# A change to a kernel

A Trainium2 kernel in Tile for eight cores. Each change is traced through the code before it is run; then its result is given, and at the end why.

## The inputs

From the reference program:

~~~python
D_MODEL = 1024
BATCH = 1
SEQ = 1024
DEPTH = 1
MEM_LEN = 256
EPS = 1e-6
SB_HEADS = 16
SB_HEAD_DIM = 64
SB_WIDTH = SB_HEADS * SB_HEAD_DIM
SB_BLOCK = 128
SSD_EXPAND = 2
SSD_INNER = SSD_EXPAND * D_MODEL
SSD_HEAD_DIM = 64
SSD_HEADS = SSD_INNER // SSD_HEAD_DIM
SSD_GROUPS = 4
SSD_HEADS_PER_GROUP = SSD_HEADS // SSD_GROUPS
SSD_STATE = 128
SSD_CONV = 4
SSD_CHUNK = 128
SSD_CONV_DIM = SSD_INNER + 2 * SSD_GROUPS * SSD_STATE
MEM_HEADS = 4
MEM_HEAD_DIM = 256
MEM_WIDTH = MEM_HEADS * MEM_HEAD_DIM
N_BRANCHES = 3
D_FF = 4 * D_MODEL
IN_SIZES = (3 * SB_WIDTH, SSD_INNER, SSD_CONV_DIM, SSD_HEADS, MEM_WIDTH, N_BRANCHES * D_MODEL)
D_IN_PROJ = int(sum(IN_SIZES))
SPLIT_POINTS = tuple(int(v) for v in np.cumsum(IN_SIZES)[:-1])
kernel_name = "hybrid_gated_stickbreak_ssd_memxattn_block"
_drawn_inputs = setup_float32
def setup_float32(seed: int = 0) -> dict:
    key = jax.random.key(0)
    ks = jax.random.split(key, 24)
    nrm = jax.random.normal
    f32 = jnp.float32
    def gain(k, n):
        return 1.0 + 0.05 * nrm(k, (DEPTH, n), f32)
    dt0 = jnp.exp(jax.random.uniform(ks[6], (DEPTH, SSD_HEADS), f32, minval=np.log(1e-3), maxval=np.log(1e-1)))
    dt_bias = dt0 + jnp.log(-jnp.expm1(-dt0))
    return {
        "x": nrm(ks[0], (BATCH, SEQ, D_MODEL), f32),
        "mem": nrm(ks[1], (BATCH, MEM_LEN, D_MODEL), f32),
        "norm_mix_pre": gain(ks[2], D_MODEL),
        "w_in": nrm(ks[3], (DEPTH, D_MODEL, D_IN_PROJ), f32) * D_MODEL ** -0.5,
        "conv_w": nrm(ks[4], (DEPTH, SSD_CONV, SSD_CONV_DIM), f32) * SSD_CONV ** -0.5,
        "conv_b": 0.02 * nrm(ks[5], (DEPTH, SSD_CONV_DIM), f32),
        "dt_bias": dt_bias,
        "a_log": jnp.log(jax.random.uniform(ks[7], (DEPTH, SSD_HEADS), f32, minval=1.0, maxval=16.0)),
        "d_skip": 1.0 + 0.1 * nrm(ks[8], (DEPTH, SSD_HEADS), f32),
        "ssd_norm": gain(ks[9], SSD_INNER),
        "norm_mem": gain(ks[10], D_MODEL),
        "w_mem_kv": nrm(ks[11], (DEPTH, D_MODEL, 2 * MEM_WIDTH), f32) * D_MODEL ** -0.5,
        "w_sb_out": nrm(ks[12], (DEPTH, SB_WIDTH, D_MODEL), f32) * SB_WIDTH ** -0.5,
        "w_ssd_out": nrm(ks[13], (DEPTH, SSD_INNER, D_MODEL), f32) * SSD_INNER ** -0.5,
        "w_mem_out": nrm(ks[14], (DEPTH, MEM_WIDTH, D_MODEL), f32) * MEM_WIDTH ** -0.5,
        "w_o": nrm(ks[15], (DEPTH, D_MODEL, D_MODEL), f32) * D_MODEL ** -0.5,
        "norm_mix_post": gain(ks[16], D_MODEL),
        "norm_mlp_pre": gain(ks[17], D_MODEL),
        "w_up": nrm(ks[18], (DEPTH, D_MODEL, D_FF), f32) * D_MODEL ** -0.5,
        "w_down": nrm(ks[19], (DEPTH, D_FF, D_MODEL), f32) * D_FF ** -0.5,
        "norm_mlp_post": gain(ks[20], D_MODEL),
    }
def setup_float32(seed=0):
    import zlib
    import numpy as np
    out = dict(_drawn_inputs(seed))
    spreads = {}
    factors = {'conv_b': 16.615, 'norm_mem': 8.0, 'd_skip': 7.632, 'ssd_norm': 8.0}
    for name, (base, spread) in spreads.items():
        noise = np.random.default_rng([zlib.crc32(name.encode()), seed]).standard_normal(out[name].shape)
        drawn = base * np.exp(spread * noise) if base else spread * noise
        out[name] = __import__('jax').numpy.asarray(drawn.astype(out[name].dtype))
    for name, factor in factors.items():
        out[name] = (out[name] * factor).astype(out[name].dtype)
    return out
def setup_inputs():
    return {k: jnp.asarray(v).astype(jnp.bfloat16) for k, v in setup_float32(0).items()}
~~~

## The kernel

This version passes the check below. Parts that the changes do not touch are left out, as marked.

~~~python
import contextlib
import concourse.bass as bass
from concourse import mybir
from concourse.replica_groups import get_cc_xor_peer_info
BF = mybir.dt.bfloat16
F32 = mybir.dt.float32
AF = mybir.ActivationFunctionType
OP = mybir.AluOpType
AX = mybir.AxisListType
EPS = 1e-6
ALL = [list(range(8))]
def input_shard_spec():
    return {}
def kernel(tc, ins, outs):
    nc = tc.nc
    out = outs[0]
    x = ins["x"][0]
    w_in = ins["w_in"][0].rearrange("(k p) c -> p k c", p=128)
    w_kv = ins["w_mem_kv"][0].rearrange("(k p) c -> p k c", p=128)
    w_sb = ins["w_sb_out"][0].rearrange("(k p) c -> p k c", p=128)
    w_ssd = ins["w_ssd_out"][0].rearrange("(k p) c -> p k c", p=128)
    w_mo = ins["w_mem_out"][0].rearrange("(k p) c -> p k c", p=128)
    w_o = ins["w_o"][0].rearrange("(k p) c -> p k c", p=128)
    w_up = ins["w_up"][0].rearrange("(k p) c -> p k c", p=128)
    w_down = ins["w_down"][0].rearrange("(k p) c -> p k c", p=128)
    pid = nc.sync.partition_id()
    gid = pid // 2
    par = pid % 2
    V, S, G, T = nc.vector, nc.scalar, nc.gpsimd, nc.tensor
    def mm(o, lhsT, rhs, start, stop):
        return T.matmul(o, lhsT, rhs, start=start, stop=stop, skip_group_check=True)
    with tc.sbuf_pool(name="cst", bufs=1) as cst, tc.sbuf_pool(name="act", bufs=1) as act, tc.sbuf_pool(name="tmp", bufs=2) as tmp, \
            tc.sbuf_pool(name="wbig", bufs=8) as wbig, tc.psum_pool(name="ps", bufs=3) as psp, tc.psum_pool(name="pz", bufs=4) as pzp, \
            tc.psum_pool(name="pa", bufs=1) as pap, nc.allow_low_precision(reason="bf16 activations"), \
            nc.allow_non_contiguous_dma(reason="slices"), contextlib.ExitStack() as est:
        def bank(dt=F32, pool=None):
            if pool is None:
                if mode[0] == 2:
                    mode[1] += 1
                    pool = pzp if mode[1] % 7 % 2 else psp
                else:
                    pool = (psp, pzp)[mode[0]]
            return pool.tile([128, 512] if dt == F32 else [128, 1024], dt, tag="b", name="b" + stg[0])
        mode = [2, 0]
        exs = contextlib.ExitStack()
        stg = ["0"]
        s2tag = dict(mem0="A", pr="A", mem1="B", prT="B", qT="C", cbm="C", br1="C", br2="D", kT="D", kTb="N", bt="D", mgT="B", h1b="E",
                     ysb="F", u2="F", carry0="G", bcm="E", sbr="J", carry1="H", fo="H", carry2="L", carry3="M", ymT="I", qa="J", qr="K")
        def s2(name, shape=(128, 1024), dt=BF):
            return act.tile(list(shape), dt, name=name, tag=s2tag[name])
        def wslot(cols, name):
            return wbig.tile([128, 8, cols], BF, name=name, tag="w")
        def wload(w, c0, cols, off, src=None):
            return nc.sync.dma_start(out=w[:, :, c0:c0 + cols], in_=(src if src is not None else w_in)[:, :, bass.ds(off, cols)])
        prow = cst.tile([40, 128], BF, name="prow")
        xh = {}
        def xload(h):
            xh[h] = wbig.tile([128, 4, 1024], BF, name=f"xh{h}", tag="w")
            for t in range(4):
                nc.sync.dma_start(out=xh[h][:, t, :], in_=x[(4 * h + t) * 128:(4 * h + t + 1) * 128, :])
        xload(1)
        nc.sync.dma_start(out=prow[0:8, :], in_=ins["norm_mix_pre"][0].rearrange("(r c) -> r c", c=128))
        nc.sync.dma_start(out=prow[8:16, :], in_=ins["norm_mem"][0].rearrange("(r c) -> r c", c=128))
        nc.sync.dma_start(out=prow[16:24, :], in_=ins["norm_mlp_pre"][0].rearrange("(r c) -> r c", c=128))
        nc.sync.dma_start(out=prow[24:40, :], in_=ins["ssd_norm"][0].rearrange("(r c) -> r c", c=128))
        wqk = wslot(384, "wqk")
        wload(wqk, 128, 128, 1024 + pid * 128)
        wload(wqk, 0, 128, pid * 128)
        xload(0)
        wv = wslot(388, "wvdz")
        wload(wv, 0, 128, 2048 + pid * 128)
# ... lines 72 to 74 left out
        crow = cst.tile([15, 128], BF, name="crow")
        cw = ins["conv_w"][0]
        cb = ins["conv_b"]
        for i, off in ((2, 2048 + gid * 128 + par * 512), (0, pid * 256), (1, pid * 256 + 128)):
            nc.sync.dma_start(out=crow[4 * i:4 * i + 4, :], in_=cw[:, bass.ds(off, 128)])
            nc.sync.dma_start(out=crow[12 + i:13 + i, :], in_=cb[:, bass.ds(off, 128)])
        wq, wk, wmq = wqk[:, :, 0:128], wqk[:, :, 128:256], wqk[:, :, 256:384]
        dtb = cst.tile([128, 4], BF, name="dtb")
        nc.sync.dma_start(out=dtb[:], in_=ins["dt_bias"][0, bass.ds(pid * 4, 4)].partition_broadcast(128))
        alg = cst.tile([128, 4], BF, name="alg")
        nc.sync.dma_start(out=alg[:], in_=ins["a_log"][0, bass.ds(pid * 4, 4)].partition_broadcast(128))
        me = []
        for t in range(2):
            mi = s2(f"mem{t}")
            nc.sync.dma_start(out=mi[:], in_=ins["mem"][0, t * 128:(t + 1) * 128, :])
            me.append(mi)
        wkk = wslot(256, "wkk")
        wload(wkk, 0, 128, pid * 128, w_kv)
# ... lines 93 to 98 left out
        dsk = cst.tile([128, 4], BF, name="dsk")
        nc.sync.dma_start(out=dsk[:], in_=ins["d_skip"][0, bass.ds(pid * 4, 4)].partition_broadcast(128))
        xo = act.tile([128, 1024], BF, name="xo")
        nc.sync.dma_start(out=xo[:], in_=x[bass.ds(pid * 128, 128), :])
        gpost = cst.tile([128, 1024], BF, name="gpost")
        gmlp = cst.tile([128, 1024], BF, name="gmlp")
        nc.sync.dma_start(out=gpost[:], in_=ins["norm_mix_post"][0].partition_broadcast(128))
        V.tensor_scalar(gpost[:], gpost[:], 0.5, None, op0=OP.mult)
        nc.sync.dma_start(out=gmlp[:], in_=ins["norm_mlp_post"][0].partition_broadcast(128))
        def a2a(dst, src):
            with tc.collective(replica_groups=ALL, shared_outs=[dst], sems=1) as cc:
                cc.remote_dma_broadcast_einops(dst, src, remote_sem=cc.sems[0], rearrange="R p S f -> S p R f")
                cc.wait_inc(cc.sems[0], 16, acquire=[dst])
        chunks = {}
        def big(key, src, shape, tag=None):
            w = act.tile(shape, BF, name="wchunk_" + tag, tag=tag) if tag else wbig.tile(shape, BF, name="wchunk", tag="w")
            hk = shape[1] // 4
            for i in range(4):
                nc.sync.dma_start(out=w[:, i * hk:(i + 1) * hk, :], in_=src[:, i * hk:(i + 1) * hk, :])
            chunks[key] = w
        ident = cst.tile([128, 128], BF, name="ident")
        V.memset(ident[:], 1.0)
        tri = cst.tile([128, 128], BF, name="tri")
        V.memset(tri[:], 1.0)
        tril = cst.tile([128, 128], BF, name="tril")
        V.memset(tril[:], 1.0)
        ones = cst.tile([128, 128], BF, name="ones")
        V.memset(ones[:], 1.0)
        umat = cst.tile([128, 128], BF, name="umat")
        V.memset(umat[:], 1.0)
        G.affine_select(out=ident[:], in_=ident[:], compare_op=OP.is_equal, fill=0.0, base=0,
                        pattern=[[-1, 128]], channel_multiplier=1)
        G.affine_select(out=tri[:], in_=tri[:], compare_op=OP.is_ge, fill=0.0, base=0,
                        pattern=[[1, 128]], channel_multiplier=-1)
        G.affine_select(out=tril[:], in_=tril[:], compare_op=OP.is_gt, fill=0.0, base=0,
                        pattern=[[1, 128]], channel_multiplier=-1)
        G.affine_select(out=umat[:], in_=umat[:], compare_op=OP.is_gt, fill=0.0, base=0,
                        pattern=[[-1, 128]], channel_multiplier=1)
        nones = cst.tile([128, 128], BF, name="nones")
        V.memset(nones[:], -1.0)
        ntri = cst.tile([128, 128], BF, name="ntri")
        V.tensor_scalar(ntri[:], tril[:], 1.0, None, op0=OP.subtract)
        nmask = cst.tile([128, 128], BF, name="nmask")
        V.tensor_scalar(nmask[:], tril[:], 1.0, 1e30, op0=OP.subtract, op1=OP.mult)
        nhalf = cst.tile([128, 16], F32, name="nhalf")
        V.memset(nhalf[:], -0.5)
        epsc = cst.tile([128, 1], F32, name="epsc")
        V.memset(epsc[:], EPS)
        prm = cst.tile([128, 64], F32, name="prm")
        pp = bank(BF)
        T.transpose(pp[:, 0:40], prow[:], ident[0:40, 0:40])
        V.tensor_copy(prm[:, 0:40], pp[:, 0:40])
        g_mix, g_mem, g_mlp, g_ssd = prm[:, 0:8], prm[:, 8:16], prm[:, 16:24], prm[:, 24:40]
        exps, silus = [], []
        def switch(name, before):
            pre = S.preload_act_table_set(name)
            for i in before:
                tc.add_manual_dep(pre.ins, i.ins.name, mybir.DependencyInfo(
                    mybir.DependencyClass.NoSync, mybir.DependencyReason.DATA), reason="table set")
            est.enter_context(tc.issue_after(pre.ins))
        switch("natural_log_exp_and_others", [])
        stg[0] = "nrm"
        def rstd_pool(ms, n, nm):
            r = tmp.tile([128, n], F32, name="rs_" + nm, tag="rs_" + nm)
            G.tensor_scalar(r[:], ms, EPS, None, op0=OP.add)
            G.tensor_tensor(r[:], r[:], nhalf[:, 0:n], op=OP.pow)
            return r
        def norm_T(src, dst, gain, i):
            junk = tmp.tile([128, 1024], BF, name="junk", tag="junk", bufs=1)
            ms = tmp.tile([128, 1], F32, name="ms", tag="ms")
            S.activation(junk[:], src[:], AF.Square, scale=1.0 / 32.0, accum_out=ms[:])
            r = rstd_pool(ms[:], 1, "n")
            un = tmp.tile([128, 1024], BF, name="un", tag="un")
            V.tensor_scalar(un[:], src[:], r[:], None, op0=OP.mult)
            p = bank(BF)
            for k in range(8):
                T.transpose(p[:, k * 128:(k + 1) * 128], un[:, k * 128:(k + 1) * 128], ident[:])
            V.tensor_tensor(dst, p[:].rearrange("p (k t) -> p k t", k=8),
                            gain.unsqueeze(2).to_broadcast([128, 8, 128]), op=OP.mult)
        wu = pap.tile([128, 512], F32, name="wu", tag="ya")
        for i in range(60):
            mm(wu[:, 0:128], nones[:], nones[:], True, True)
        uTh = [act.tile([128, 8, 512], BF, name=f"uT{i}", tag=f"uT{i}") for i in range(2)]
        def uTs(k, t0, nt):
            o = t0 % 4 * 128
            return uTh[t0 // 4][:, k, o:o + nt * 128]
        def in_norm(h, pool):
            xs = xh[h]
            ms = tmp.tile([128, 4], F32, name="ms4_", tag="ms4_")
            mh = tmp.tile([128, 1], F32, name="mh_", tag="mh_")
            ja = tmp.tile([128, 1024], BF, name="jka", tag="junk", bufs=1)
            jb = tmp.tile([128, 1024], BF, name="jkb", tag="un")
            def sq_v(t, c0, c1, o):
                V.scalar_tensor_tensor(jb[:, c0:c1], xs[:, t, c0:c1], 1.0 / 1024, xs[:, t, c0:c1], op0=OP.mult, op1=OP.mult,
                                       accum_out=o)
            def sq_s(t, c0, c1, o):
                S.activation(ja[:, c0:c1], xs[:, t, c0:c1], AF.Square, scale=1.0 / 32.0, accum_out=o)
            dgx = tmp.tile([128, 4, 128], BF, name="dgx", tag="dgx", bufs=1)
            with tc.high_priority():
                sq_s(0, 0, 1024, ms[:, 0:1])
                sq_v(1, 0, 1024, ms[:, 1:2])
                sq_s(2, 0, 1024, ms[:, 2:3])
                sq_v(3, 0, 512, ms[:, 3:4])
                sq_s(3, 512, 1024, mh[:])
                (V if h else G).tensor_tensor(ms[:, 3:4], ms[:, 3:4], mh[:], op=OP.add)
                S.activation(ms[:], ms[:], AF.Ln, bias=epsc[:])
                S.activation(ms[:], ms[:], AF.Exp, scale=-0.5)
                for t in range(4):
                    if h:
                        V.tensor_scalar(dgx[:, t, :], ident[:], ms[:, t:t + 1], None, op0=OP.mult)
                    else:
                        S.activation(dgx[:, t, :], ident[:], AF.Copy, scale=ms[:, t:t + 1])
            for k in range(8):
                p = bank(pool=pool if h or k % 2 else pzp)
                for t in range(4):
                    mm(p[:, t * 128:(t + 1) * 128], xs[:, t, k * 128:(k + 1) * 128], dgx[:, t, :], t == 0, t == 3)
                if k % 2:
                    V.tensor_scalar(uTh[h][:, k, :], p[:], g_mix[:, k:k + 1], None, op0=OP.mult)
                else:
                    S.activation(uTh[h][:, k, :], p[:], AF.Copy, scale=g_mix[:, k:k + 1])
        qT = s2("qT")
        kT = [s2("kT"), s2("kTb")]
        vt = act.tile([128, 8, 128], BF, name="vt", tag="vt")
        for i in range(2):
            G.memset(kT[i][64 - 64 * i:128 - 64 * i, :], 0.0)
        dtr = act.tile([128, 8, 4], F32, name="dtr")
        def proj_qk(h, w):
            p = bank()
            for k in range(8):
                mm(p[:], w[:, k, :], uTs(k, h * 4, 4), k == 0, k == 7)
            hs = slice(h * 512, (h + 1) * 512)
            def evac():
                if w is wk:
                    V.tensor_copy(kT[0][0:64, hs], p[0:64, :])
                    S.activation(kT[1][64:128, hs], p[64:128, :], AF.Copy)
                else:
                    V.tensor_scalar(qT[:, hs], p[:], 0.125, None, op0=OP.mult)
            return evac
        def proj_v(t0):
            p = bank()
            for i in range(2):
                for k in range(8):
                    mm(p[:, i * 132:i * 132 + 132], uTs(k, t0 + i, 1), wv[:, k, 0:132], i == 0 and k == 0, k == 7)
            pv = p[:, 0:264].rearrange("p (t c) -> p t c", t=2)
            def evac():
                S.activation(vt[:, t0:t0 + 2, :], pv[:, :, 0:128], AF.Copy)
                V.tensor_tensor(dtr[:, t0:t0 + 2, :], pv[:, :, 128:132], dtb[:].unsqueeze(1).to_broadcast([128, 2, 4]), op=OP.add)
            return evac
        mode[0] = 0
        stg[0] = "nrm"
        in_norm(1, pzp)
        stg[0] = "qk"
        proj_qk(1, wk)()
        proj_qk(1, wq)()
        stg[0] = "nrm"
        in_norm(0, psp)
        stg[0] = "vdt"
        proj_v(6)()
        proj_v(4)()
        ysb = s2("ysb", (128, 8, 128))
        carry = [s2(f"carry{i}") for i in range(4)]
        for c in carry:
            G.memset(c[:], 0.0)
        dt = act.tile([128, 32], F32, name="dt")
        da = act.tile([128, 32], BF, name="da")
        de = tmp.tile([128, 32], F32, name="de")
        na = cst.tile([128, 4], F32, name="na")
        ex = act.tile([128, 3, 8, 4], F32, name="ex")
        dec = act.tile([128, 8, 4, 128], BF, name="dec", tag="dec")
        xr = act.tile([128, 3, 1027], BF, name="xr", tag="xr")
        V.memset(xr[:, :, 0:3], 0.0)
        nbb = cst.tile([128, 1], F32, name="nbb")
        bcm = s2("bcm")
        bcg = [wbig.tile([128, 8, 512], BF, name=f"bcg{h}", tag="w") for h in range(2)]
        bct = act.tile([128, 2, 1024], BF, name="bct")
        mT = act.tile([128, 8, 256], BF, name="mT", tag="mT")
        kvm = act.tile([128, 512], BF, name="kvm")
        kva = act.tile([128, 8, 512], BF, name="kva", tag="xc")
        qa = s2("qa", (128, 8, 128))
        qr = s2("qr", (128, 8, 128))
        sbr = s2("sbr", (128, 8, 128))
        gr = act.tile([128, 8, 384], BF, name="gr")
        ssr = act.tile([128, 8, 256], BF, name="ssr")
        late_ex = {}
        def a2l(i, dst, src):
            cc = late_ex["cc"]
            cc.remote_dma_broadcast_einops(dst, src, remote_sem=cc.sems[i], rearrange="R p S f -> S p R f")
            cc.wait_inc(cc.sems[i], 16, acquire=[dst])
        xcv = act.tile([128, 3, 512], BF, name="xcv", tag="xe")
        cdg = act.tile([128, 4, 128], BF, name="cdg")
# ... lines 289 to 291 left out
        nmx = tmp.tile([128, 4], F32, name="nmx")
        sm = tmp.tile([128, 4], F32, name="sm")
        def conv4(h, j, dst, res=None):
            acc = tmp.tile([128, 512], F32, name="acc", tag="tt")
            for w in range(4):
                src = xr[:, j, w + h * 512:w + h * 512 + 512]
                cwv = prm[:, 40 + 4 * j + w:41 + 4 * j + w]
                if w == 0:
                    V.tensor_scalar(acc[:], src, cwv, None, op0=OP.mult)
                else:
                    V.scalar_tensor_tensor(dst if w == 3 and dst is not None else acc[:], src, cwv, acc[:],
                                           op0=OP.mult, op1=OP.add)
                if w == 3 and res is not None:
                    res.append(acc)
                yield 0, (lambda: None)
        def conv_pool(h, j):
            acc = act.tile([128, 512], F32, name="pacc", tag="xdt")
            tp = act.tile([128, 512], BF, name="ptap", tag="hst")
            for w in range(4):
                cwv = prm[:, 40 + 4 * j + w:41 + 4 * j + w].to_broadcast([128, 512])
                G.tensor_tensor(tp[:] if w else acc[:], xr[:, j, w + h * 512:w + h * 512 + 512], cwv, op=OP.mult)
                if w:
                    G.tensor_tensor(acc[:] if w < 3 else xcv[:, j + 2 * h, :], acc[:], tp[:], op=OP.add)
        def xproj(h, j, c0):
            stg[0] = "xbc"
            p = bank()
            for k in range(8):
                mm(p[:], wx[:, k, c0:c0 + 128], uTs(k, h * 4, 4), k == 0, k == 7)
            return lambda: V.tensor_copy(xr[:, j, 3 + h * 512:3 + (h + 1) * 512], p[:])
        def seg(c):
            stg[0] = "ssdt"
            p = bank()
            mm(p[:], umat[:], dec[:, c, :, :].rearrange("p a b -> p (a b)"), True, True)
            return lambda: exps.append(S.activation(dec[:, c, :, :].rearrange("p a b -> p (a b)"), p[:], AF.Exp))
        NG = 5
        ga = act.tile([128, 8, 384], BF, name="ga", tag="ga")
        def gate_mm(t):
            stg[0] = "gate"
            p = bank()
            for k in range(8):
                mm(p[:, 0:384], uTs(k, t, 1), wg[:, k, :], k == 0, k == 7)
            return lambda: S.activation(ga[:, t, :], p[:, 0:384], AF.Copy if t < NG else AF.Tanh, scale=1.0 if t < NG else 0.5)
        def mainq():
            stg[0] = "qk"
            yield 2.1, proj_qk(0, wk)
            yield 1.1, proj_v(2)
            yield 1.1, proj_v(0)
            yield 2.1, xproj(0, 2, 256)
            yield 2.1, xproj(1, 2, 256)
            stg[0] = "qk"
            yield 2.1, proj_qk(0, wq)
            stg[0] = "memq"
            for h in (0, 1):
                p = bank()
                for k in range(8):
                    mm(p[:], wmq[:, k, :], uTs(k, h * 4, 4), k == 0, k == 7)
                def ev(h=h, p=p):
                    V.tensor_scalar(qa[:, h * 4:h * 4 + 4, :], p[:].rearrange("p (a b) -> p a b", a=4), 1.0 / 16, None, op0=OP.mult)
                    if h:
                        a2a(qr[:], qa[:])
                yield 2.1, ev
            for u in range(4):
                h, j = u // 2, u % 2
                yield 2.1, xproj(h, j, j * 128)
                yield .26, seg(2 * u)
                yield .26, seg(2 * u + 1)
            for t in range(NG):
                yield 1.6, gate_mm(t)
        def sideq():
            nop = lambda: None
            stg[0] = "bc"
            pp = bank(BF)
            T.transpose(pp[:, 0:15], crow[:], ident[0:15, 0:15])
            def ev():
                V.tensor_copy(prm[:, 40:55], pp[:, 0:15])
                V.tensor_scalar(nbb[:], prm[:, 54:55], -1.0, None, op0=OP.mult)
                S.activation(na[:], alg[:], AF.Exp)
                V.tensor_scalar(na[:], na[:], -1.0, None, op0=OP.mult)
            yield 0, ev
            yield "mem"
            for t in range(2):
                junk = tmp.tile([128, 1024], BF, name="junk", tag="junk", bufs=1)
                ms = tmp.tile([128, 1], F32, name="ms", tag="ms")
                S.activation(junk[:], me[t][:], AF.Square, scale=1.0 / 32.0, accum_out=ms[:])
                r = rstd_pool(ms[:], 1, "n")
                yield 0, nop
                un = tmp.tile([128, 1024], BF, name="un", tag="un")
# ... lines 379 to 382 left out
                for k in range(8):
                    T.transpose(p[:, k * 128:(k + 1) * 128], un[:, k * 128:(k + 1) * 128], ident[:])
                def ev(p=p, t=t):
                    V.tensor_tensor(mT[:, :, t * 128:(t + 1) * 128], p[:].rearrange("p (k t) -> p k t", k=8),
                                    g_mem.unsqueeze(2).to_broadcast([128, 8, 128]), op=OP.mult)
                yield .55, ev
            yield "kv"
            stg[0] = "kv"
            p = bank()
            for k in range(8):
                mm(p[:, 0:256], wkk[:, k, 0:128], mT[:, k, :], k == 0, False)
            for t in range(2):
                for k in range(8):
                    mm(p[:, 256 + t * 128:384 + t * 128], mT[:, k, t * 128:(t + 1) * 128], wkk[:, k, 128:256], False, k == 7)
            def ev2():
                V.tensor_copy(kvm[:], p[:])
                with tc.collective(replica_groups=ALL, shared_outs=[kva[:]], sems=1) as cc:
                    cc.remote_dma_broadcast_einops(kva[:], kvm[:], remote_sem=cc.sems[0], repeat="R p f -> S p R f")
                    cc.wait_inc(cc.sems[0], 16, acquire=[kva[:]])
            yield 2.2, ev2
            yield "dt"
            dtf = dtr[:].rearrange("p c h -> p (c h)")
            S.activation(de[:], dtf, AF.Exp)
            yield 0, nop
            V.tensor_scalar(de[:], de[:], 2.0 ** 50, None, op0=OP.min)
            yield 0, nop
            S.activation(dt[:], de[:], AF.Ln, bias=1.0)
            yield 0, nop
            V.tensor_tensor(dt[:], dt[:], dtf, op=OP.max)
            V.tensor_tensor(da[:].rearrange("p (c h) -> p c h", c=8), dt[:].rearrange("p (c h) -> p c h", c=8),
                            na[:].unsqueeze(1).to_broadcast([128, 8, 4]), op=OP.mult)
            yield 0, nop
            for c in range(8):
# ... lines 416 to 424 left out
            for h in range(2):
# ... lines 426 to 428 left out
                sg = tmp.tile([128, 512], F32, name="sg", tag="tt")
# ... lines 430 to 460 left out
                def ev(p=p, h2=h2):
                    V.tensor_reduce(nmx[:, 2 * h2:2 * h2 + 2], p[:].rearrange("p (a b) -> p a b", a=2), axis=AX.X, op=OP.max)
                    V.tensor_scalar(nmx[:, 2 * h2:2 * h2 + 2], nmx[:, 2 * h2:2 * h2 + 2], -1.0, None, op0=OP.mult)
                    for hh in range(2):
                        h = 2 * h2 + hh
                        exps.append(S.activation(pr[:, h, :], p[:, hh * 256:(hh + 1) * 256], AF.Exp, bias=nmx[:, h:h + 1],
                                                 accum_out=sm[:, h:h + 1]))
# ... lines 468 to 502 left out
        NU = len(units)
        wsum = sum(0.4 + u["n"] / 512 for u in units)
        def s_z(u):
            z = u["z"] = pzp.tile([128, 512], F32, tag="b", name="zb")
            n, kb = u["n"], u["kb"]
            mm(z[:, 0:n], kT[u["i"]][:, kb * 128:(kb + 1) * 128], qT[:, u["q0"]:u["q0"] + n], True, not u["diag"])
            if u["diag"]:
                mm(z[:, 0:128], ident[:], nmask[:], False, True)
        def s_exp1(u):
            n = u["n"]
            u["e"] = tmp.tile([128, 512], BF, name="e", tag="e", bufs=4)
            S.activation(u["e"][:, 0:n], u["z"][:, 0:n], AF.Exp)
            V.tensor_scalar(u["e"][:, 0:n], u["e"][:, 0:n], 2.0 ** 50, None, op0=OP.min)
        def s_ln(u):
            n, e = u["n"], u["e"]
            S.activation(e[:, 0:n], e[:, 0:n], AF.Ln, bias=1.0)
        def s_max(u):
            n, e, q0 = u["n"], u["e"], u["q0"]
            V.tensor_tensor(e[:, 0:n], u["z"][:, 0:n], e[:, 0:n], op=OP.max)
            if u["kb"] > 0:
                c, cn = carry[u["i"] + 2 * (u["kb"] % 2)], carry[u["i"] + 2 * ((u["kb"] + 1) % 2)]
                V.tensor_tensor(cn[:, q0:q0 + n], c[:, q0:q0 + n], e[:, 0:n], op=OP.add)
        def s_tri(u):
            n, q0 = u["n"], u["q0"]
            m = n - 128 if u["diag"] else n
            mm(u["z"][:, 0:n], ntri[:], u["e"][:, 0:n], False, m == 0)
            if m > 0:
                c = carry[u["i"] + 2 * (u["kb"] % 2)]
                mm(u["z"][:, n - m:n], nones[:], c[:, q0 + n - m:q0 + n], False, True)
        def s_exp2(u):
            n = u["n"]
            u["w"] = tmp.tile([128, 512], BF, name="wt", tag="wt", bufs=4)
            exps.append(S.activation(u["w"][:, 0:n], u["z"][:, 0:n], AF.Exp))
        def s_av(u):
            ch, kb, i = u["ch"], u["kb"], u["i"]
            new = ch not in yac
            if new:
                yac[ch] = pap.tile([128, 512], F32, name="yacc", tag="ya")
# ... lines 541 to 545 left out
            if kb == 0 and i == 1:
                yt_ = tmp.tile([128, 512], BF, name="ytok", tag="wt", bufs=4)
                def tail2(yt_=yt_, ch=ch):
                    p = bank(BF, psp) if ch else pap.tile([128, 1024], BF, name="yT", tag="ya")
                    for c in range(4):
                        T.transpose(p[:, c * 128:(c + 1) * 128], yt_[:, c * 128:(c + 1) * 128], ident[:])
                    S.activation(ysb[:, 4 * ch:4 * ch + 4, :], p[:, 0:512].rearrange("p (c t) -> p c t", c=4), AF.Copy)
                def tail1(ya=ya, yt_=yt_):
                    with tc.high_priority():
                        V.tensor_copy(yt_[:], ya[:])
                    late.append(tail2)
# ... lines 557 to 561 left out
        def run_side():
            if done["send"]:
                return
            if done["blk"] is not None:
                if done["n"] < gate_at[done["blk"]]:
                    return
                done["blk"] = None
            try:
                r = next(sq)
            except StopIteration:
                done["send"] = True
                return
            if isinstance(r, str):
                done["blk"] = r
                run_side()
            else:
                done["main"] += r[0]
                late.append(r[1])
        def fill(target):
            todo = late[:]
# ... lines 582 to 590 left out
            late.extend(more)
            while done["main"] < target and not done["mend"]:
                try:
                    r = next(mq)
# ... lines 595 to 598 left out
                done["m"] = done.get("m", 0) + 1
                late.append(r[1])
        done["m"] = 0
        stg[0] = "sb"
        EN = mybir.EngineType
        with tc.manual_schedule(engines={EN.SP}):
            acc_w = 0.0
            s_z(units[0])
            for t in range(NU + 3):
                if t >= 2 and t - 2 < NU:
                    s_tri(units[t - 2])
                if t + 1 < NU:
# ... lines 611 to 613 left out
                if t < NU:
                    s_exp1(units[t])
                    acc_w += 0.4 + units[t]["n"] / 512
                if t >= 1 and t - 1 < NU:
                    s_ln(units[t - 1])
                    s_max(units[t - 1])
                if t >= 2 and t - 2 < NU:
                    s_exp2(units[t - 2])
                fill(40.0 * acc_w / wsum)
            while not (done["mend"] and done["send"]) or late:
                fill(1e9)
        xc = act.tile([128, 2, 1024], BF, name="xc", tag="xc")
        stg[0] = "sb"
        a2l(0, sbr[:], ysb[:])
        switch("silu_and_others", exps)
        NZ = 2
        zs = act.tile([128, 8, 256], BF, name="zs")
        def z_mm(t):
            p = psp.tile([128, 512], F32, tag="b", name="bz")
            for k in range(8):
                mm(p[:, 0:256], uTs(k, t, 1), wv[:, k, 132:388], k == 0, k == 7)
            silus.append(S.activation(zs[:, t, :], p[:, 0:256], AF.Silu))
        for t in range(NZ):
            z_mm(t)
        stg[0] = "conv"
        for h in range(2):
            for j in range(2):
                if h and j:
                    p = bank(pool=psp)
                    for w in range(4):
                        mm(p[:], cdg[:, w, :], xr[:, j, w + 512:w + 1024], w == 0, w == 3)
                    src = p[:]
                else:
                    src = xcv[:, j + 2 * h, :]
                silus.append(S.activation(xc[:, j, h * 512:h * 512 + 512], src, AF.Silu, bias=prm[:, 52 + j:53 + j]))
        stg[0] = "ssd"
        mode[0] = 1
        cbm = s2("cbm", (128, 8, 128))
        for c2 in range(2):
# ... lines 653 to 657 left out
            V.tensor_tensor(cbm[:, c2 * 4:c2 * 4 + 4, :], p[:].rearrange("p (a b) -> p a b", a=4),
                            tri[:].unsqueeze(1).to_broadcast([128, 4, 128]), op=OP.mult)
        dcol = cst.tile([128, 2], F32, name="dcol")
        dsv = dsk[:].rearrange("p (t i) -> p t i", t=2)
        V.tensor_copy(dcol[0:64, :], dsv[0:64, :, 0])
        V.tensor_copy(dcol[64:128, :], dsv[64:128, :, 1])
        ddg = cst.tile([128, 2, 128], BF, name="ddg")
        for i in range(2):
            V.tensor_scalar(ddg[:, i, :], ident[:], dcol[:, i:i + 1], None, op0=OP.mult)
        xdt = act.tile([128, 8, 256], BF, name="xdt", tag="xdt")
        xe = act.tile([128, 8, 256], BF, name="xe", tag="xe")
        bt = s2("bt", (128, 8, 128))
        for c2 in range(4):
            p = bank(BF)
            for cc in range(2):
                for j in range(3):
                    c = 2 * c2 + cc
                    T.transpose(p[:, cc * 384 + j * 128: cc * 384 + (j + 1) * 128],
                                (bct[:, 0] if j == 2 else xc[:, j])[:, c * 128:(c + 1) * 128], ident[:])
            for cc in range(2):
                c = 2 * c2 + cc
                V.tensor_tensor(xdt[:, c, :].rearrange("p (h d) -> p h d", h=4),
                                p[:, cc * 384:cc * 384 + 256].rearrange("p (h d) -> p h d", h=4),
                                dt[:, 4 * c:4 * c + 4].unsqueeze(2).to_broadcast([128, 4, 64]), op=OP.mult)
                G.tensor_tensor(xe[:, c, :].rearrange("p (h d) -> p h d", h=4),
                                xdt[:, c, :].rearrange("p (h d) -> p h d", h=4),
                                ex[:, 1, c, :].unsqueeze(2).to_broadcast([128, 4, 64]), op=OP.mult)
            S.activation(bt[:, 2 * c2:2 * c2 + 2, :],
                         p[:, 0:768].rearrange("p (c a) -> p c a", c=2)[:, :, 256:384], AF.Copy)
        hsts = [act.tile([128, 256], F32, name="hst0", tag="hst"), tmp.tile([128, 256], F32, name="hst1", tag="dgx", bufs=1)]
        hy = act.tile([128, 2, 8, 256], BF, name="hy", tag="xr")
        hb, yg = hy[:, 0, :, :], hy[:, 1, :, :]
        for c in range(7):
# ... lines 691 to 693 left out
            if c == 0:
                V.tensor_copy(hst[:], p[:, 0:256])
            else:
                V.tensor_tensor(hst[:].rearrange("p (h d) -> p h d", h=4), hpr[:].rearrange("p (h d) -> p h d", h=4),
                                ex[:, 2, c, :].unsqueeze(2).to_broadcast([128, 4, 64]), op=OP.mult)
                V.tensor_tensor(hst[:], hst[:], p[:, 0:256], op=OP.add)
            S.activation(hb[:, c + 1, :], hst[:], AF.Copy)
        for c in range(8):
# ... lines 702 to 707 left out
            if c > 0:
                mm(p[:, 256:512], bct[:, 1, c * 128:(c + 1) * 128], hb[:, c, :], False, True)
                yt = tmp.tile([128, 256], F32, name="yt", tag="yt")
# ... lines 711 to 733 left out
        def gate(b, h):
            return gc[:, b * 1024 + h * 512:b * 1024 + h * 512 + 512]
        brb = [act.tile([128, 1024], BF, name="br0", tag="xe"), s2("br1"), s2("br2")]
        pmt = []
        def merge(bi, h, p, first=False, last=False):
            hs = slice(h * 512, (h + 1) * 512)
            V.scalar_tensor_tensor(brb[bi][:, hs], gate(bi, h), 1.0, p[:], op0=OP.add, op1=OP.mult)
        def merge_T(bi, h, first=False, last=False):
            for k in range(4):
                mm(pmt[h][:, k * 128:(k + 1) * 128], brb[bi][:, (4 * h + k) * 128:(4 * h + k + 1) * 128], ident[:],
                   first and k == 0, last and k == 3)
# ... lines 745 to 759 left out
        sst = act.tile([128, 16, 128], BF, name="sst", tag="xdt")
        msg = tmp.tile([128, 4], F32, name="msg")
        junk = tmp.tile([128, 1024], BF, name="junk", tag="junk", bufs=1)
# ... lines 763 to 768 left out
        rg = tmp.tile([128, 4], F32, name="rg")
# ... lines 770 to 796 left out
        def rstd_act(ms, scale, bias, nm):
            r = tmp.tile([128, 1], F32, name="ra_" + nm)
            S.activation(r[:], ms, AF.Ln, scale=scale, bias=bias)
            S.activation(r[:], r[:], AF.Exp, scale=-0.5)
            return r
# ... lines 802 to 808 left out
        ms2 = tmp.tile([128, 2], F32, name="ms2")
# ... lines 810 to 815 left out
        mg2 = act.tile([128, 1024], BF, name="mg2", tag="xe")
# ... lines 817 to 821 left out
        for h in range(2):
            hs = slice(h * 512, (h + 1) * 512)
            jk = tmp.tile([128, 512], BF, name="jk", tag="e", bufs=4)
# ... lines 825 to 829 left out
        h1 = act.tile([128, 1024], F32, name="h1", tag="mT")
        u2 = s2("u2", (128, 8, 128))
        dg = tmp.tile([128, 128], BF, name="dg", tag="dg", bufs=1)
# ... lines 833 to 843 left out
        ms3 = tmp.tile([128, 1], F32, name="ms3")
        junk2 = tmp.tile([128, 1024], BF, name="junk2", tag="junk", bufs=1)
        S.activation(junk2[:], h1[:], AF.Square, scale=1.0 / 32, accum_out=ms3[:])
        c2_ = tmp.tile([128, 1], F32, name="c2_")
        V.tensor_scalar(c2_[:], ms3[:], EPS, None, op0=OP.add)
        V.reciprocal(c2_[:], c2_[:])
        c4_ = tmp.tile([128, 1], F32, name="c4_")
        V.tensor_tensor(c4_[:], c2_[:], c2_[:], op=OP.mult)
        ht = act.tile([128, 32, 128], BF, name="ht", tag="xc")
# ... lines 853 to 856 left out
        for j in range(8):
# ... lines 858 to 864 left out
            rl = tmp.tile([128, 512], F32, name="rl", tag="tt")
# ... lines 866 to 874 left out
        ms4 = tmp.tile([128, 2], F32, name="ms4")
        fg = act.tile([128, 1024], F32, name="fg", tag="xe")
        for h in range(2):
            hs = slice(h * 512, (h + 1) * 512)
            jk = tmp.tile([128, 512], BF, name="jk", tag="e", bufs=4)
# ... lines 880 to 886 left out
        foa = [act.tile([128, 2, 8, 256], BF, name=f"foa{i}", tag=f"uT{i}") for i in range(2)]
# ... lines 888 to 911 left out
~~~

## The check

Each version is built for the chip and then run in the instruction-level simulator with its race detector on. The run must end, and the outputs must be finite and agree with the reference within bounds. A version can fail by a data race, a semaphore race, a deadlock, NaN or inf, wrong values, a read of memory that it has not written, or a refusal by the build. The simulator fills memory that was never written with NaN and refuses most reads of bytes that still belong to an earlier tile. Tile gives a tile its slot at its first write; tiles of one tag take their slots in the order in which the code first writes them, while other ready work may be reordered; a deadlock over slots is found when the kernel is built.

## Change 1, to the kernel above

~~~diff
--- before.py
+++ after.py
@@ -57,12 +57,13 @@
         def xload(h):
             xh[h] = wbig.tile([128, 4, 1024], BF, name=f"xh{h}", tag="w")
             for t in range(4):
+                if h and t == 2:
+                    nc.sync.dma_start(out=prow[0:8, :], in_=ins["norm_mix_pre"][0].rearrange("(r c) -> r c", c=128))
+                    nc.sync.dma_start(out=prow[8:16, :], in_=ins["norm_mem"][0].rearrange("(r c) -> r c", c=128))
+                    nc.sync.dma_start(out=prow[16:24, :], in_=ins["norm_mlp_pre"][0].rearrange("(r c) -> r c", c=128))
+                    nc.sync.dma_start(out=prow[24:40, :], in_=ins["ssd_norm"][0].rearrange("(r c) -> r c", c=128))
                 nc.sync.dma_start(out=xh[h][:, t, :], in_=x[(4 * h + t) * 128:(4 * h + t + 1) * 128, :])
         xload(1)
-        nc.sync.dma_start(out=prow[0:8, :], in_=ins["norm_mix_pre"][0].rearrange("(r c) -> r c", c=128))
-        nc.sync.dma_start(out=prow[8:16, :], in_=ins["norm_mem"][0].rearrange("(r c) -> r c", c=128))
-        nc.sync.dma_start(out=prow[16:24, :], in_=ins["norm_mlp_pre"][0].rearrange("(r c) -> r c", c=128))
-        nc.sync.dma_start(out=prow[24:40, :], in_=ins["ssd_norm"][0].rearrange("(r c) -> r c", c=128))
         wqk = wslot(384, "wqk")
         wload(wqk, 128, 128, 1024 + pid * 128)
         wload(wqk, 0, 128, pid * 128)
@@ -137,9 +138,9 @@
         nones = cst.tile([128, 128], BF, name="nones")
         V.memset(nones[:], -1.0)
         ntri = cst.tile([128, 128], BF, name="ntri")
-        V.tensor_scalar(ntri[:], tril[:], 1.0, None, op0=OP.subtract)
+        G.tensor_scalar(ntri[:], tril[:], 1.0, None, op0=OP.subtract)
         nmask = cst.tile([128, 128], BF, name="nmask")
-        V.tensor_scalar(nmask[:], tril[:], 1.0, 1e30, op0=OP.subtract, op1=OP.mult)
+        G.tensor_scalar(nmask[:], tril[:], 1.0, 1e30, op0=OP.subtract, op1=OP.mult)
         nhalf = cst.tile([128, 16], F32, name="nhalf")
         V.memset(nhalf[:], -0.5)
         epsc = cst.tile([128, 1], F32, name="epsc")
@@ -176,15 +177,31 @@
             V.tensor_tensor(dst, p[:].rearrange("p (k t) -> p k t", k=8),
                             gain.unsqueeze(2).to_broadcast([128, 8, 128]), op=OP.mult)
         wu = pap.tile([128, 512], F32, name="wu", tag="ya")
-        for i in range(60):
+        for i in range(26):
             mm(wu[:, 0:128], nones[:], nones[:], True, True)
         uTh = [act.tile([128, 8, 512], BF, name=f"uT{i}", tag=f"uT{i}") for i in range(2)]
         def uTs(k, t0, nt):
             o = t0 % 4 * 128
             return uTh[t0 // 4][:, k, o:o + nt * 128]
-        def in_norm(h, pool):
+        rsn = act.tile([128, 8], F32, name="rsn")
+        rsh = act.tile([128, 8], F32, name="rsh")
+        rsb = [act.tile([128, 512], BF, name=f"rsb{h}") for h in range(2)]
+        def in_T(h, pools):
             xs = xh[h]
-            ms = tmp.tile([128, 4], F32, name="ms4_", tag="ms4_")
+            p = [bank(BF, pool) for pool in pools]
+            for t in range(4):
+                for k in range(8):
+                    o = k % 2 * 512 + t * 128
+                    T.transpose(p[k // 2][:, o:o + 128], xs[:, t, k * 128:(k + 1) * 128], ident[:])
+            for k in range(8):
+                pk = p[k // 2][:, k % 2 * 512:k % 2 * 512 + 512]
+                if k % 2 or k == 6:
+                    V.tensor_scalar(uTh[h][:, k, :], pk, g_mix[:, k:k + 1], None, op0=OP.mult)
+                else:
+                    S.activation(uTh[h][:, k, :], pk, AF.Copy, scale=g_mix[:, k:k + 1])
+        def in_rs(h):
+            xs = xh[h]
+            ms = rsn[:, 4 * h:4 * h + 4]
             mh = tmp.tile([128, 1], F32, name="mh_", tag="mh_")
             ja = tmp.tile([128, 1024], BF, name="jka", tag="junk", bufs=1)
             jb = tmp.tile([128, 1024], BF, name="jkb", tag="un")
@@ -193,29 +210,22 @@
                                        accum_out=o)
             def sq_s(t, c0, c1, o):
                 S.activation(ja[:, c0:c1], xs[:, t, c0:c1], AF.Square, scale=1.0 / 32.0, accum_out=o)
+            sq_s(0, 0, 1024, ms[:, 0:1])
+            sq_v(1, 0, 1024, ms[:, 1:2])
+            sq_s(2, 0, 1024, ms[:, 2:3])
+            sq_v(3, 0, 512, ms[:, 3:4])
+            sq_s(3, 512, 1024, mh[:])
+            G.tensor_tensor(ms[:, 3:4], ms[:, 3:4], mh[:], op=OP.add)
+            S.activation(ms, ms, AF.Ln, bias=epsc[:])
+            S.activation(ms, ms, AF.Exp, scale=-0.5)
+            G.tensor_scalar(rsh[:, 4 * h:4 * h + 4], ms, 0.5, None, op0=OP.mult)
             dgx = tmp.tile([128, 4, 128], BF, name="dgx", tag="dgx", bufs=1)
-            with tc.high_priority():
-                sq_s(0, 0, 1024, ms[:, 0:1])
-                sq_v(1, 0, 1024, ms[:, 1:2])
-                sq_s(2, 0, 1024, ms[:, 2:3])
-                sq_v(3, 0, 512, ms[:, 3:4])
-                sq_s(3, 512, 1024, mh[:])
-                (V if h else G).tensor_tensor(ms[:, 3:4], ms[:, 3:4], mh[:], op=OP.add)
-                S.activation(ms[:], ms[:], AF.Ln, bias=epsc[:])
-                S.activation(ms[:], ms[:], AF.Exp, scale=-0.5)
-                for t in range(4):
-                    if h:
-                        V.tensor_scalar(dgx[:, t, :], ident[:], ms[:, t:t + 1], None, op0=OP.mult)
-                    else:
-                        S.activation(dgx[:, t, :], ident[:], AF.Copy, scale=ms[:, t:t + 1])
-            for k in range(8):
-                p = bank(pool=pool if h or k % 2 else pzp)
-                for t in range(4):
-                    mm(p[:, t * 128:(t + 1) * 128], xs[:, t, k * 128:(k + 1) * 128], dgx[:, t, :], t == 0, t == 3)
-                if k % 2:
-                    V.tensor_scalar(uTh[h][:, k, :], p[:], g_mix[:, k:k + 1], None, op0=OP.mult)
-                else:
-                    S.activation(uTh[h][:, k, :], p[:], AF.Copy, scale=g_mix[:, k:k + 1])
+            for t in range(4):
+                V.tensor_scalar(dgx[:, t, :], ident[:], ms[:, t:t + 1], None, op0=OP.mult)
+            p = bank(pool=psp)
+            for t in range(4):
+                mm(p[:, t * 128:(t + 1) * 128], ones[:], dgx[:, t, :], t == 0, t == 3)
+            S.activation(rsb[h][:], p[:], AF.Copy)
         qT = s2("qT")
         kT = [s2("kT"), s2("kTb")]
         vt = act.tile([128, 8, 128], BF, name="vt", tag="vt")
@@ -229,10 +239,10 @@
             hs = slice(h * 512, (h + 1) * 512)
             def evac():
                 if w is wk:
-                    V.tensor_copy(kT[0][0:64, hs], p[0:64, :])
-                    S.activation(kT[1][64:128, hs], p[64:128, :], AF.Copy)
+                    V.tensor_tensor(kT[0][0:64, hs], p[0:64, :], rsb[h][0:64, :], op=OP.mult)
+                    V.tensor_tensor(kT[1][64:128, hs], p[64:128, :], rsb[h][64:128, :], op=OP.mult)
                 else:
-                    V.tensor_scalar(qT[:, hs], p[:], 0.125, None, op0=OP.mult)
+                    V.scalar_tensor_tensor(qT[:, hs], p[:], 0.125, rsb[h][:], op0=OP.mult, op1=OP.mult)
             return evac
         def proj_v(t0):
             p = bank()
@@ -241,17 +251,21 @@
                     mm(p[:, i * 132:i * 132 + 132], uTs(k, t0 + i, 1), wv[:, k, 0:132], i == 0 and k == 0, k == 7)
             pv = p[:, 0:264].rearrange("p (t c) -> p t c", t=2)
             def evac():
-                S.activation(vt[:, t0:t0 + 2, :], pv[:, :, 0:128], AF.Copy)
-                V.tensor_tensor(dtr[:, t0:t0 + 2, :], pv[:, :, 128:132], dtb[:].unsqueeze(1).to_broadcast([128, 2, 4]), op=OP.add)
+                for i in range(2):
+                    t = t0 + i
+                    S.activation(vt[:, t, :], pv[:, i, 0:128], AF.Copy, scale=rsn[:, t:t + 1])
+                    V.scalar_tensor_tensor(dtr[:, t, :], pv[:, i, 128:132], rsn[:, t:t + 1], dtb[:], op0=OP.mult, op1=OP.add)
             return evac
         mode[0] = 0
         stg[0] = "nrm"
-        in_norm(1, pzp)
+        in_T(1, [pzp] * 4)
+        in_rs(1)
         stg[0] = "qk"
         proj_qk(1, wk)()
         proj_qk(1, wq)()
         stg[0] = "nrm"
-        in_norm(0, psp)
+        in_T(0, [pzp, pzp, psp, pzp])
+        in_rs(0)
         stg[0] = "vdt"
         proj_v(6)()
         proj_v(4)()
@@ -317,7 +331,7 @@
             p = bank()
             for k in range(8):
                 mm(p[:], wx[:, k, c0:c0 + 128], uTs(k, h * 4, 4), k == 0, k == 7)
-            return lambda: V.tensor_copy(xr[:, j, 3 + h * 512:3 + (h + 1) * 512], p[:])
+            return lambda: V.tensor_tensor(xr[:, j, 3 + h * 512:3 + (h + 1) * 512], p[:], rsb[h][:], op=OP.mult)
         def seg(c):
             stg[0] = "ssdt"
             p = bank()
@@ -330,7 +344,8 @@
             p = bank()
             for k in range(8):
                 mm(p[:, 0:384], uTs(k, t, 1), wg[:, k, :], k == 0, k == 7)
-            return lambda: S.activation(ga[:, t, :], p[:, 0:384], AF.Copy if t < NG else AF.Tanh, scale=1.0 if t < NG else 0.5)
+            return lambda: S.activation(ga[:, t, :], p[:, 0:384], AF.Copy if t < NG else AF.Tanh,
+                                        scale=(rsn if t < NG else rsh)[:, t:t + 1])
         def mainq():
             stg[0] = "qk"
             yield 2.1, proj_qk(0, wk)
@@ -346,7 +361,8 @@
                 for k in range(8):
                     mm(p[:], wmq[:, k, :], uTs(k, h * 4, 4), k == 0, k == 7)
                 def ev(h=h, p=p):
-                    V.tensor_scalar(qa[:, h * 4:h * 4 + 4, :], p[:].rearrange("p (a b) -> p a b", a=4), 1.0 / 16, None, op0=OP.mult)
+                    V.scalar_tensor_tensor(qa[:, h * 4:h * 4 + 4, :].rearrange("p a b -> p (a b)"), p[:], 1.0 / 16, rsb[h][:],
+                                           op0=OP.mult, op1=OP.mult)
                     if h:
                         a2a(qr[:], qa[:])
                 yield 2.1, ev
@@ -627,12 +643,12 @@
         a2l(0, sbr[:], ysb[:])
         switch("silu_and_others", exps)
         NZ = 2
-        zs = act.tile([128, 8, 256], BF, name="zs")
+        zs = act.tile([128, 8, 256], BF, name="zs", tag="mT")
         def z_mm(t):
             p = psp.tile([128, 512], F32, tag="b", name="bz")
             for k in range(8):
                 mm(p[:, 0:256], uTs(k, t, 1), wv[:, k, 132:388], k == 0, k == 7)
-            silus.append(S.activation(zs[:, t, :], p[:, 0:256], AF.Silu))
+            silus.append(S.activation(zs[:, t, :], p[:, 0:256], AF.Silu, scale=rsn[:, t:t + 1]))
         for t in range(NZ):
             z_mm(t)
         stg[0] = "conv"
~~~

### Trace

**Step 1. Hunks in diff order.**
- a) The four `prow` loads move into `xload`, before the t = 2 load of h = 1.
- b) `ntri` and `nmask` are computed by G instead of V.
- c) Warm-up matmuls into `wu` drop from 60 to 26.
- d) New act tiles are `rsn`, `rsh` (F32, 8 columns) and `rsb[0..1]` (BF, 512 columns). `in_norm` splits into `in_T` (raw transposes, four BF banks) and `in_rs` (statistics, then one psp bank into `rsb[h]`). Tag `ms4_` disappears.
- e) Evacuations of `proj_qk`, `proj_v`, `xproj`, `gate_mm`, memory-q and `z_mm` gain the factor r.
- f) The calls become `in_T(1, [pzp]*4)`, `in_rs(1)`, and later `in_T(0, [pzp, pzp, psp, pzp])`, `in_rs(0)`.
- g) `zs` takes tag `mT`.

**Step 2. `prow`.** Is every row still written before the transpose? `xload(1)` runs t = 0, 1, then the four loads at `if h and t == 2`, then t = 2, 3. Rows 0:8, 8:16, 16:24 and 24:40 make 40. `xload(0)` skips them because h is 0. `prow = cst.tile(...)` stands above the function. The reader, `T.transpose(pp[:, 0:40], prow[:], ...)`, comes later in program order, so Tile waits for all four DMAs.

**Step 3. G operands.** `ntri`, `nmask` and `tril` are BF tiles in SBUF, so the Trainium skill's rule that GpSimd cannot touch PSUM is kept. `tril` was last written by `G.affine_select`. The skill warns that consecutive Pool instructions do not order the Q7 cores against each other, but here Tile orders the two reads of `tril` after its write; besides, every partition reads only its own row: core k reads what core k wrote. Values are 0 or -1 for `ntri` and 0 or -1e30 for `nmask`, as before.

**Step 4. Warm-up.** Does anything read `wu`? No printed line does; it only holds the `ya` bank until its last matmul. Fewer matmuls change time alone.

**Step 5. Transposes.** For t = 0, k = 0..7 the targets are p0 at 0, p0 at 512, p1 at 0, and so on to p3 at 512. For t = 2, k = 5 it is p2 at 512 + 256 = 768, ending at 896. For t = 3, k = 7 it is p3 at 896, ending at 1024. A bank is `[128, 1024]` BF, 2 KiB, so all fits. Input and output are both BF. Runs of 128 are even and start on 4-byte boundaries, the case where each element lands at its own address. Transposes overwrite, so cleared bits spoil no sum in these banks.

Block t of a half lies at columns t*128, and `uTs` reads `t0 % 4 * 128`; the layout agrees with the old `uTh`.

**Step 6. Two readers of one bank.** For k = 0 ACT reads p0's first half and for k = 1 V reads its second half. Can they collide? The skill says read against read in one bank and quadrant does raise an error. Both are accesses to one PSUM tile, though, and Tile orders any same-bank pair of two engines within a tensor. Bank p3 has k = 6 and 7 both on V. No unordered pair remains.

**Step 7. PSUM slots.** pzp has 4, psp 3, pap 1. `pp` came from `bank(BF)` in mode 2: `mode[1]` is 1, 1 % 7 % 2 = 1, pzp. `in_T(1)` takes four pzp tiles; its fourth waits for `pp`, freed by the `prm` copy, which needs nothing later.

The psp sequence is: `in_rs(1)`, wk, wq, then p2 of `in_T(0)`. That fourth tile needs the first slot, freed by `S.activation(rsb[h][:], p[:], AF.Copy)`. This needs `dgx`, the statistics and `xh[1]`, none of which waits for `in_T(0)`. The three pzp tiles of `in_T(0)` wait for `in_T(1)` evacuations, which need only `g_mix`. `in_rs(0)` waits for the wk evacuation, which needs `rsb[1]`. No cycle appears.

**Step 8. Statistics.** For h = 1, `ms = rsn[:, 4:8]`, and `xh[1]` holds blocks 4..7. `sq_s`, `sq_v`, `sq_s` fill columns 0, 1, 2; column 3 is a half from V plus `mh` from ACT, added by G in SBUF. Ln with `epsc`, then Exp at -0.5, gives r. G then writes `rsh[:, 4:8]` as r/2. For h = 0 columns 0:4 follow. All eight columns of both tiles are written before their readers in program order. The ScalarE accumulator followed by a reader is ordered by Tile.

**Step 9. Broadcast.** Is `rsb` laid out with tokens in columns? `ones.T @ dgx[:, t, :]` sums over partitions, so output column j is r of token j on every row. Starts are t == 0 and then False; the first clears the bank's bits and the other three write clear columns, hence overwrite. `ones` is never masked. `dgx` has bufs=1: the h = 0 writes wait for the h = 1 matmuls.

**Step 10. Names and tags of `rsb`.** The two tiles are built in a comprehension with names `rsb0`, `rsb1` and no tag. Would they share one slot? If they did, `rsb[0]`'s first write would wait for `rsb[1]`'s last read in `xproj(1, ...)`. The names passed differ, and a tag following the name gives each its own slot. The printed lines do not show how a tag is derived inside a comprehension, so a little doubt stays.

**Step 11. Uses of r.**
- `kT[0][0:64]` takes `p[0:64]` and `rsb[h][0:64]`; `kT[1]` uses 64:128 throughout. Each has one PSUM and one SBUF input, so the two-PSUM-input rule is kept.
- qT is `p * 0.125 * r`.
- vt takes `rsn[:, t:t+1]`, tokens being rows; t0 = 6 reads columns 6 and 7.
- dtr is `p * r + dtb`, `[128, 4]` on all three.
- xr and qa use `rsb[h]` over 512 columns; `qa[:, 4h:4h+4, :]` flattens to 512 contiguous columns.
- Gates for t < 5 use r with Copy; the rest use tanh(r/2 · p), matching 0.5.
- z is silu(r · p).

Every printed reader of `uTs` is therefore scaled once. r is rounded to bf16 in `rsb`, as it was in the old `dgx`. Lines 711 to 733 and others are left out, so an unseen direct reader of `uTs` is not judged.

**Step 12. `zs` on tag `mT`.** Shape `[128, 8, 256]` BF is 4 KiB, like `mT` and `h1`. Among the printed tiles of the tag, first writes run `mT`, `zs`, `h1`. `mT` is last read by the printed kv matmuls, issued through `sideq`, which the loop `while not (done["mend"] and done["send"]) or late` exhausts before `z_mm(0)`. `h1` is created well after the SSD part; the readers of `zs` sit in left-out lines, but nothing printed puts one after `h1`.

**Step 13. Space.** `rsb` adds 2 KiB and `zs` gives back 4 KiB, so the total shrinks.

**Step 14. Weighing.** No printed line yields a fault. The riskiest new access is the shared bank of `in_T`, read by ACT and V, closed by `if k % 2 or k == 6` acting on one tile `p[k // 2]` whose pairs Tile orders. Residual doubt lies in the untagged `rsb` pair and unseen readers of `uTs`. The forecast is that the version will pass.

Verdict before the run: it passes the check (chance of passing: 82 in 100).

### Result

The version passed the check.

## Why change 1 passed

A near version was refused by the build:

~~~text
ValueError: Not enough space for pool "wbig" with 64 kb per partition, max_allocated=0 in MemoryType.SB. There was 62.1875 kb per partition left
Pool allocated at kernel.py:42
~~~

From that version to this one:

~~~diff
--- before.py
+++ after.py
@@ -644,5 +644,5 @@
         switch("silu_and_others", exps)
         NZ = 2
-        zs = act.tile([128, 8, 256], BF, name="zs")
+        zs = act.tile([128, 8, 256], BF, name="zs", tag="mT")
         def z_mm(t):
             p = psp.tile([128, 512], F32, tag="b", name="bz")
~~~

The tightest place is SBUF space. The near version stopped with 62.1875 kb left for `wbig`, which needs 64: eight slots of 8 KiB, since one `xh` tile is 4 × 1024 × 2 bytes. It was 1.8125 KiB short.

The only line that differs is `zs = act.tile([128, 8, 256], BF, name="zs")`. Untagged, it has a slot of its own of 8 × 256 × 2 = 4096 bytes. With `tag="mT"` it shares the slot of `mT` (4096 bytes) and `h1` (1024 × 4 = 4096), so that slot does not grow. 4 KiB comes back, which leaves about 66.19 kb for the pool.

The kernel before the change had `zs` untagged too. What fitted it was the absence of `rsb0` and `rsb1` (1 KiB each) and of `rsn` and `rsh` (32 bytes each). The rule is the message's own: what is left must cover the pool.

Sharing is sound because the last printed reads of `mT` are the kv matmuls in `sideq`. The loop `while not (done["mend"] and done["send"]) or late` drains `sideq` before `z_mm(0)` first writes `zs`. The later readers of `zs` stand in left-out lines. The pass shows that the simulator found no stale read there.

On a chip. No chip run of this version is shown, and a pass in the simulator leaves that open.

The trace in hindsight. The forecast was right. Step 12 decided it together with step 13: one shows `mT` free for `zs`, the other that 4 KiB comes back. Step 13 leaves out `rsn` and `rsh`, 64 bytes together, which does not alter "the total shrinks"; it did not see how near the limit was, though only the message gives that figure.

Steps 11 and 12 rested partly on left-out lines, and step 10 on an unseen naming rule. The pass settles these doubts: the build found no deadlock over the slots of `rsb0` and `rsb1`, and in the simulator no unseen reader of `uTs` or `zs` broke the result.

To carry over. When a change adds tiles and moves an existing tile onto a shared tag, add up the bytes against the remaining pool, then check that the tag's earlier tile has had its last read before the new first write.
